# A change to a kernel

A Trainium2 kernel in raw Bass. Each change is traced through the code before it is run; then its result is given, and at the end why.

## The inputs

From the reference program:

~~~python
D_MODEL = 2048
BATCH = 1
SEQ = 256
DEPTH = 2
D_MIX = D_MODEL
ATTN_WIDTH = D_MIX // 2
ATTN_HEAD_DIM = 128
ATTN_HEADS = ATTN_WIDTH // ATTN_HEAD_DIM
ROPE_DIM = ATTN_HEAD_DIM // 4
ROPE_THETA = 500000.0
MOBA_BLOCK = 256
MOBA_TOPK = 3
Q_CHUNK = 16
SSD_WIDTH = D_MIX - ATTN_WIDTH
SSD_HEAD_DIM = 64
SSD_HEADS = SSD_WIDTH // SSD_HEAD_DIM
SSD_GROUPS = 2
SSD_STATE = 128
SSD_CONV = 4
SSD_CHUNK = 128
CONV_DIM = SSD_WIDTH + 2 * SSD_GROUPS * SSD_STATE
IN_DIM = 3 * ATTN_WIDTH + SSD_WIDTH + CONV_DIM + SSD_HEADS
D_FF = 4 * D_MODEL
NORM_EPS = 1e-6
kernel_name = "hymba_moba_ssd_sandwich_trunk"
_drawn_inputs = setup_inputs
def setup_inputs(seed: int = 0) -> dict:
    key = jax.random.key(seed)
    ks = jax.random.split(key, 18)
    f32 = jnp.float32
    def normal(k, shape, scale):
        return jax.random.normal(k, shape, f32) * scale
    def gain(k, shape):
        return 1.0 + 0.05 * jax.random.normal(k, shape, f32)
    x = jax.random.normal(ks[0], (BATCH, SEQ, D_MODEL), f32)
    offset = jax.random.randint(ks[1], (BATCH, 1), 0, 4096, dtype=jnp.int32)
    positions = offset + jnp.arange(SEQ, dtype=jnp.int32)[None, :]
    dt_init = jnp.exp(jax.random.uniform(ks[9], (DEPTH, SSD_HEADS), f32,
                                         math.log(1e-3), math.log(1e-1)))
    dt_bias = dt_init + jnp.log(-jnp.expm1(-dt_init))
    a_log = jnp.log(jax.random.uniform(ks[10], (DEPTH, SSD_HEADS), f32, 1.0, 16.0))
    return {
        "x": x,
        "positions": positions,
        "pre_mix_norm": gain(ks[2], (DEPTH, D_MODEL)),
        "post_mix_norm": gain(ks[3], (DEPTH, D_MODEL)),
        "pre_mlp_norm": gain(ks[4], (DEPTH, D_MODEL)),
        "post_mlp_norm": gain(ks[5], (DEPTH, D_MODEL)),
        "w_in": normal(ks[6], (DEPTH, D_MODEL, IN_DIM), D_MODEL ** -0.5),
        "conv_w": normal(ks[7], (DEPTH, SSD_CONV, CONV_DIM), SSD_CONV ** -0.5),
        "conv_b": normal(ks[8], (DEPTH, CONV_DIM), 0.01),
        "dt_bias": dt_bias,
        "a_log": a_log,
        "d_skip": gain(ks[11], (DEPTH, SSD_HEADS)),
        "attn_out_norm": gain(ks[12], (DEPTH, ATTN_WIDTH)),
        "ssd_out_norm": gain(ks[13], (DEPTH, SSD_WIDTH)),
        "w_out": normal(ks[14], (DEPTH, D_MIX, D_MODEL), D_MIX ** -0.5),
        "w_up": normal(ks[15], (DEPTH, D_MODEL, D_FF), D_MODEL ** -0.5),
        "w_down": normal(ks[16], (DEPTH, D_FF, D_MODEL), D_FF ** -0.5),
    }
def setup_inputs(seed=0):
    import zlib
    import numpy as np
    out = dict(_drawn_inputs(seed))
    spreads = {}
    factors = {'conv_b': 6.096}
    for name, (base, spread) in spreads.items():
        noise = np.random.default_rng([zlib.crc32(name.encode()), seed]).standard_normal(out[name].shape)
        drawn = base * np.exp(spread * noise) if base else spread * noise
        out[name] = __import__('jax').numpy.asarray(drawn.astype(out[name].dtype))
    for name, factor in factors.items():
        out[name] = (out[name] * factor).astype(out[name].dtype)
    return out
~~~

## The kernel

This version passes the check below. Parts that the changes do not touch are left out, as marked.

~~~python
from contextlib import ExitStack
import numpy as np
import concourse.bass as bass
from concourse import mybir
ALU = mybir.AluOpType
ACT = mybir.ActivationFunctionType
AX = mybir.AxisListType
F32 = mybir.dt.float32
F32R = mybir.dt.float32r
I32 = mybir.dt.int32
BF16 = mybir.dt.bfloat16
P = 128
DEPTH, D, SEQ, DFF = 2, 2048, 256, 8192
TT = SEQ // P
KT = D // P
HEADS, DH, ROPE, THETA = 8, 128, 32, 500000.0
HALF = ROPE // 2
AW = HEADS * DH
SH, SP_, SG, SN, TAPS = 16, 64, 2, 128, 4
SW = SH * SP_
CONV = SW + 2 * SG * SN
EPS = 1e-6
NEG = -3e38
RING = 4
CK = 2
# ... lines 26 to 31 stand in the diff
QB = DFF // QUARTERS // CB
NB = B_MLP + QUARTERS * 2 * QB
MIX_SLOTS = B_MLP * NC
COL_Q, COL_K, COL_V, COL_Z, COL_XBC = 0, AW, 2 * AW, 3 * AW, 3 * AW + SW
COL_DT = COL_XBC + CONV
NCT = CONV // P
G_MIX, G_MLP, G_ATTN, G_SSD = 0, KT, 2 * KT, 2 * KT + AW // P
G_TAP = G_SSD + SW // P
G_BIAS = G_TAP + TAPS * NCT
NPRM = G_BIAS + NCT
# ... lines 42 to 59 left out
AD_SSDT = [87, 89, 94, 95]
ATTNT_BANK, SSDT_BANK = [0, 1, 3, 0], [2, 2, 2, 3]
X_SUM, X_MS, X_INV, X_EPS, Y_SUM, Y_MS, Y_INV, A_MS, A_INV, S0_MS, S0_INV, S1_MS, S1_INV = range(13)
NST = 13
# ... lines 64 to 70 stand in the diff
def is_first(q, i):
    return type(q) is int and type(i) is int and q == 0 and i == 0
def leaves(b):
    return NC * (b + 1) + AHEAD - 1
def trunk(nc, x, positions, pre_mix_norm, post_mix_norm, pre_mlp_norm, post_mlp_norm, w_in, conv_w,
          conv_b, dt_bias, a_log, d_skip, attn_out_norm, ssd_out_norm, w_out, w_up, w_down, out):
    ctx = ExitStack()
    with ctx:
        def sb(name, shape, dt=F32):
            return ctx.enter_context(nc.sbuf_tensor(name, shape, dt))
# ... lines 81 to 84 left out
        a_hi = sb("a_hi", [P, KT, SEQ], F32R)
        a_lo = sb("a_lo", [P, KT, SEQ], F32R)
        u_hi = sb("u_hi", [P, KT, SEQ], F32R)
        u_lo = sb("u_lo", [P, KT, SEQ], F32R)
        ybuf = sb("ybuf", [P, TT * D])
        xbcT = sb("xbcT", [P, NCT, SEQ])
        x_tok = sb("x_tok", [P, TT, SW])
        v_tok = sb("v_tok", [P, TT, AW])
        zg = sb("zg", [P, D])
        b_tok = sb("b_tok", [P, SG, SN])
# ... lines 95 to 102 stand in the diff
        cmask = sb("cmask", [P, P], BF16)
        ident_b = sb("ident_b", [P, P], BF16)
        ones = sb("ones", [P, P])
        cosT = sb("cosT", [ROPE, SEQ])
        sinT = sb("sinT", [ROPE, SEQ])
# ... lines 108 to 110 left out
        row = sb("row", [P, 3, SH])
        row_all = sb("row_all", [P, DEPTH + 1, 3, SH])
        minus_half = sb("minus_half", [P, 2])
        freq = sb("freq", [ROPE, 2])
        sq = sb("sq", [P, TT, 4])
        ysq = sb("ysq", [P, TT, 4])
        st = sb("st", [P, NST, TT])
        dts = sb("dts", [P, 8, TT, SH])
        adt_hi = sb("adt_hi", [P, TT, SH], F32R)
        adt_lo = sb("adt_lo", [P, TT, SH], F32R)
        decay = sb("decay", [P, 2, SH])
        mx = sb("mx", [P, 4])
# ... lines 123 to 127 left out
        M = [ctx.enter_context(nc.psum_tensor(f"M{i}", [P, CB], F32)) for i in range(4)]
        qk = ybuf[:, :].rearrange("p (h s) -> p h s", s=SEQ)
        attn = ybuf[:, 0:TT * AW].rearrange("p (h t d) -> p h t d", t=TT, d=DH)
        y = ybuf[:, :].rearrange("p (t n) -> p t n", t=TT)
# ... lines 132 to 147 stand in the diff
        junk = cbm[:, :, :].rearrange("p a n -> p (a n)")
        up_banks = 2 * QB * QUARTERS
        per = dict(
            hi_ready=NB * NC,
            split_done=NB * NC,
            mm_done=NB * NC,
            x_ready=16,
# ... lines 155 to 157 left out
            prm_ready=1, wdt_landed=16, wdt_hi_ready=1, wdt_ready=1,
# ... lines 159 to 162 left out
            sega_hi=8, sega_ready=8, seg_mm=8, sege_ready=8, segm_ready=8, yd_mm=8, yoff_mm=2,
            y_added=4, yoff_mul=2, yoff_added=2,
            rope_swapped=8, rope_mul=8, rope_cos=8, rope_ready=8,
            score_mm=4, nmax_ready=4, probs_ready=4, pt_mm=4, pt_a=4, pt_v=4, pv_mm=4, attn_out=4,
# ... lines 167 to 173 stand in the diff
            dve_chain=DVE_LINKS,
        )
        sem = {n: ctx.enter_context(nc.semaphore(n)) for n in per}
        raw_landed = [ctx.enter_context(nc.semaphore(f"raw_landed{s}")) for s in range(RING)]
        acc_free = [ctx.enter_context(nc.semaphore(f"acc_free{i}")) for i in range(2)]
        names = ["const_step", "const_ready", "ident_ready", "prm_landed", "out_norms_landed", "row_landed", "row_ready", "pos_landed",
# ... lines 180 to 182 left out
        once = {n: ctx.enter_context(nc.semaphore(n)) for n in names}
        def upto(name, l, n):
            return sem[name], l * per[name] + n
        def chunk(b, c):
            return b * NC + c
# ... lines 188 to 191 left out
        def heads8(a, t, g):
            return a[:, t, g * CB:(g + 1) * CB].rearrange("p (h n) -> p h n", h=SH // SG)
        def per_head(a, g):
            n = SH // SG
# ... lines 196 to 199 left out
        def load_x(engine, c):
            engine.dma_start(x_sb[:, :, c * CB:(c + 1) * CB],
                             x[0, :, c * CB:(c + 1) * CB].rearrange("(t p) n -> p t n", p=P))\
                .then_inc(x_landed[c], 16)
        def load_parameters(engine, landed, r0, n, a):
            engine.dma_start(probs[r0:r0 + n, 0:DEPTH * P].rearrange("r (l n) -> r l n", n=P),
                             a.rearrange("l (r n) -> r l n", n=P)).then_inc(once[landed], 16)
        @block.sync
        def _(sp):
            def load(b, c, src):
                sp.wait_ge(sem["split_done"], chunk(b, c) + 1)
                sp.dma_start(raw[:, c % RING].rearrange("p (k n) -> p k n", k=CK),
                             src.rearrange("(k p) n -> p k n", p=P)).then_inc(raw_landed[c % RING], 16)
# ... lines 213 to 219 stand in the diff
                        load_block(l * NB + b0 + i, w_in, l, 0, i * CB + c0)
                with sp.Fori(0, B_MLP - B_OUT) as i:
                    load_block(l * NB + B_OUT + i, w_out, l, 0, i * CB)
                with sp.Fori(0, QUARTERS) as q:
                    with sp.Fori(0, QB) as i:
                        load_block(l * NB + q * (2 * QB) + i + B_MLP, w_up, l, 0, q * (QB * CB) + i * CB)
                    with sp.Fori(0, QB) as i:
                        load_block(l * NB + q * (2 * QB) + i + (B_MLP + QB), w_down, l, q * (QB * CB), i * CB)
            for c in range(AHEAD):
                load(DEPTH * NB, c, w_in[0, c * CK * P:(c + 1) * CK * P, COL_XBC:COL_XBC + CB])
            for c in range(4):
                sp.wait_ge(*upto("x_ready", DEPTH, 2 * (c + 1)))
                for t in range(TT):
                    sp.dma_start(out[0, t * P:(t + 1) * P, c * CB:(c + 1) * CB],
                                 x_sb[:, t, c * CB:(c + 1) * CB]).then_inc(once["out_landed"], 16)
            for s in range(RING):
                sp.wait_ge(raw_landed[s], 16 * (2 * DEPTH * NB + (1 if s < AHEAD else 0)))
            sp.wait_ge(once["out_landed"], 16 * 4 * TT)
        @block.gpsimd
        def _(pool):
            step, ready = once["const_step"], once["const_ready"]
            pool.memset(ident[:], 0.0).then_inc(step, 1)
# ... lines 242 to 245 left out
            pool.affine_select(out=ident[:], in_=ident[:], compare_op=ALU.not_equal, fill=1.0, base=0,
                               pattern=[[-1, P]], channel_multiplier=1).then_inc(once["ident_ready"], 1)
            load_parameters(pool, "out_norms_landed", G_ATTN, AW // P, attn_out_norm)
            load_parameters(pool, "out_norms_landed", G_SSD, SW // P, ssd_out_norm)
# ... lines 250 to 256 stand in the diff
            pool.memset(wdt_w, 0.0).then_inc(step, 1)
            pool.memset(ones[:], 1.0).then_inc(ready, 1)
            pool.memset(convr[:, :, :, 0:TAPS - 1], 0.0).then_inc(ready, 1)
            pool.wait_ge(step, 5)
            pool.affine_select(out=tri[:], in_=tri[:], compare_op=ALU.is_ge, fill=0.0, base=0,
                               pattern=[[1, P]], channel_multiplier=-1).then_inc(ready, 1)
            pool.affine_select(out=low_w, in_=low_w, compare_op=ALU.is_gt, fill=0.0, base=0,
# ... lines 264 to 269 stand in the diff
                pool.dma_start(row_all[:, 0:DEPTH, i], a.partition_broadcast(P)).then_inc(once["row_landed"], 16)
            pool.wait_ge(step, 7)
# ... lines 272 to 279 stand in the diff
            pool.tensor_scalar(cosT[:], tab_turn, -2.0, 1.0, ALU.mult, ALU.add).then_inc(once["table_ready"], 1)
            pool.memset(row_all[:, DEPTH], 0.0).then_inc(once["row_ready"], 1)
            pool.wait_ge(once["row_landed"], 16 * 3)
            pool.tensor_copy(row[:], row_all[:, 0]).then_inc(once["row_ready"], 1)
            pool.wait_ge(once["row_ready"], 2)
            with pool.Fori(0, DEPTH) as l:
                def power(name, n, k_out, k_in, waited, w_n):
# ... lines 287 to 293 stand in the diff
                for i in range(TT * SG):
                    t, g = divmod(i, SG)
                    pool.tensor_tensor(heads8(ys, t, g), heads8(x_tok, t, g), per_head(row[:, 2], g),
# ... lines 297 to 306 left out
                def rope_cos(r):
                    pool.wait_ge(*upto("rope_swapped", l, r + 1))
                    pool.wait_ge(once["table_ready"], 1)
                    pool.tensor_tensor(qk[0:ROPE, 2 * r:2 * r + 2], qk[0:ROPE, 2 * r:2 * r + 2],
                                       cosT[:].unsqueeze(1).broadcast_to([ROPE, 2, SEQ]),
# ... lines 312 to 320 left out
                power("y", 1, Y_INV, Y_MS, "y_ms", 1).then_inc(sem["y_inv"], 1)
                pool.wait_ge(once["prm_copied"], DEPTH)
                pool.wait_ge(*upto("xT_ready", l, 16))
                pool.tensor_copy(row[:].rearrange("p i n -> p (i n)"),
                                 row_all[:].rearrange("p l i n -> p (l i n)")[:, bass.ds(l * (3 * SH) + 3 * SH, 3 * SH)])
                pool.tensor_copy(prm[:], prm_next[:].rearrange("p l n -> p (l n)")[:, bass.ds(l * NPRM, NPRM)])\
                    .then_inc(sem["prm_ready"], 1)
                power("y", 2, Y_INV, Y_MS, "y_ms", 2).then_inc(sem["y_inv"], 1)
        @block.scalar
        def _(act):
            act.dma_start(tab_pos.bitcast(I32), positions[0].partition_broadcast(ROPE))\
# ... lines 332 to 341 stand in the diff
                act.wait_ge(raw_landed[c % RING], (b * (NC // RING) + c // RING + 1) * 16)
                act.wait_ge(sem["mm_done"], chunk(b, c) + 1)
                act.activation(w_hi[:, c % RING], raw[:, c % RING], ACT.Copy).then_inc(sem["hi_ready"], 1)
            round_hi(0, 0)
            act.wait_ge(once["prm_mm"], DEPTH)
            act.activation(prm[:], M[2][:, 0:NPRM], ACT.Copy).then_inc(sem["prm_ready"], 1)
            round_hi(0, 1)
# ... lines 349 to 354 stand in the diff
                def square(in_, total, extra=0):
                    if squares[0] or extra:
                        act.wait_ge(*upto("squared", l, squares[0] + extra))
                    act.activation(junk, in_, ACT.Square, accum_out=total).then_inc(sem["squared"], 1)
                    squares[0] += 1
                def load_gain(gains):
                    act.dma_start(zg[:], gains[bass.ds(l, 1)].rearrange("a n -> (a n)").partition_broadcast(P))\
                        .then_inc(sem["gain_landed"], 16)
                def x_hi(n, j, gain):
                    act.wait_ge(*upto("xT_mm", l, 8 * n + j + 1))
                    for kk in range(2):
                        k = 2 * j + kk
                        ins = act.activation(a_hi[:, k], M[j % 4][:, kk * SEQ:(kk + 1) * SEQ], ACT.Copy,
                                             scale=prm[:, gain + k:gain + k + 1])
                    ins.then_inc(sem["xT_hi"], 1)
                def x_squares(n, c):
                    act.wait_ge(*upto("x_ready", l, 8 * n + 2 * c + 2))
# ... lines 372 to 381 left out
                def to_hi(name, n, j, bank, gain):
                    act.wait_ge(*upto(name + "_mm", l, n))
                    for kk in range(2):
                        k = 2 * j + kk
                        ins = act.activation(u_hi[:, k], M[bank][:, kk * SEQ:(kk + 1) * SEQ], ACT.Copy,
                                             scale=prm[:, gain + k:gain + k + 1])
                    ins.then_inc(sem[name + "_hi"], 1)
                act.wait_ge(*upto("prm_ready", l, 1))
                for slot in range(AHEAD, MIX_SLOTS + AHEAD):
                    b, c = divmod(slot, NC)
# ... lines 392 to 398 stand in the diff
                    if slot == AD_DT:
                        act.wait_ge(*upto("dt_abs", l, 1))
                        act.activation(dts[:, DT_EXP], dts[:, DT_ABS], ACT.Exp, scale=-1.0)\
                            .then_inc(sem["dt_exp"], 1)
                        act.activation(row[:, 1], row[:, 1], ACT.Exp).then_inc(sem["row_exp"], 1)
                    if slot == AD_DECAY:
                        act.wait_ge(*upto("decay_mm", l, 1))
                        act.activation(decay[:].rearrange("p a n -> p (a n)"), M[0][:, 0:2 * SH], ACT.Exp)\
                            .then_inc(sem["decay_ready"], 1)
                    for i in range(3):
                        if slot == leaves(i) + 3:
                            act.wait_ge(*upto("conv_step", l, 16 * (i + 1)))
                            act.activation(xbcT[:, 4 * i:4 * i + 4], xbcT[:, 4 * i:4 * i + 4], ACT.Silu)\
                                .then_inc(sem["silu_ready"], 1)
                    for i in range(TT * SG):
                        if slot == AD_XTOK + i:
                            t, g = divmod(i, SG)
                            act.wait_ge(*upto("xtok_mm", l, i + 1))
                            act.activation(x_tok[:, t, g * CB:(g + 1) * CB], M[i][:], ACT.Copy)\
                                .then_inc(sem["xtok_ready"], 1)
                    if slot == AD_CB:
                        act.wait_ge(*upto("btok_mm", l, 1))
                        act.activation(b_tok[:].rearrange("p g n -> p (g n)"), M[0][:, 0:SG * SN], ACT.Copy)\
                            .then_inc(sem["btok_ready"], 1)
                    if slot == AD_STATE:
                        act.wait_ge(*upto("state_mm", l, 1))
                        act.activation(wk[:, 2], M[0][:], ACT.Copy)
                        act.activation(wk[:, 3], M[3][:], ACT.Copy).then_inc(sem["state_ready"], 1)
# ... lines 427 to 432 left out
                    for p in range(4):
                        if slot == AD_SOFT[p]:
                            act.wait_ge(*upto("nmax_ready", l, p + 1))
                            for hh in range(2):
                                o = hh * 3 * P
                                act.activation(probs[:, o:o + 2 * P], M[0][:, hh * 2 * P:(hh + 1) * 2 * P],
                                               ACT.Exp, bias=mx[:, 2 * hh + 1:2 * hh + 2], scale=DH ** -0.5,
# ... lines 440 to 444 left out
                        if slot == AD_PT[p]:
                            act.wait_ge(*upto("pt_mm", l, p + 1))
                            act.activation(probsT[:, 0:3 * P], M[1][:, 0:3 * P], ACT.Copy).then_inc(sem["pt_a"], 1)
                    for i in range(2):
                        if slot == leaves(B_V + i):
                            act.wait_ge(*through(l, B_V + i))
                            for t in range(TT):
                                act.activation(v_tok[:, t, i * CB:(i + 1) * CB], acc[(B_V + i) % 2][t][:], ACT.Copy,
                                               scale=st[:, X_INV, t:t + 1]).then_inc(acc_free[(B_V + i) % 2], 1)
                    for g in range(SG):
                        if slot == leaves(B_Z + g):
                            act.wait_ge(*through(l, B_Z + g))
                            for t in range(TT):
                                act.activation(zs[:, t, g * CB:(g + 1) * CB], acc[(B_Z + g) % 2][t][:], ACT.Silu,
                                               scale=st[:, X_INV, t:t + 1]).then_inc(acc_free[(B_Z + g) % 2], 1)
# ... lines 460 to 483 left out
                def up_pair(q, i):
                    for j in range(2):
# ... lines 486 to 498 left out
                        for k in range(2):
                            n = q * (2 * QB) + i * 4 + (2 * j + k)
                            act.wait_ge(*upto("u_sq", l, n + 1))
                            act.activation(wk[:, k], acc[1 - j][k][:], ACT.Relu).then_inc(acc_free[1 - j], 1)
# ... lines 503 to 531 left out
        def _(pe):
            pe.wait_ge(once["ident_ready"], 1)
            pe.wait_ge(once["prm_landed"], 16 * 4)
            pe.wait_ge(once["out_norms_landed"], 16 * 2)
            for l in range(DEPTH):
                pe.transpose(M[2 + l][:, 0:NPRM], probs[0:NPRM, l * P:(l + 1) * P], ident[0:NPRM, 0:NPRM])\
                    .then_inc(once["prm_mm"], 1)
            def take(b, c):
                pe.wait_ge(sem["split_done"], RING + 1 + chunk(b, c))
            def token_chunk(c, par, s_hi, s_lo):
                for kk in range(CK):
                    k = c * CK + kk
                    wh, wl = (w[:, c % RING, kk * CB:(kk + 1) * CB] for w in (w_hi, w_lo))
# ... lines 545 to 551 left out
            def feature_chunk(c, par, lo_ready=None):
# ... lines 553 to 556 left out
                if lo_ready:
                    for kk in range(CK):
                        k = c * CK + kk
                        for m in range(CB // P):
                            pe.matmul(o(m), w(w_hi, kk, m), a_hi[:, k], start=(k == 0 and m % 2 == 0), stop=False,
                                      skip_group_check=True)
                            pe.matmul(o(m), w(w_lo, kk, m), a_hi[:, k], start=False, stop=False,
                                      skip_group_check=True)
                    pe.wait_ge(*lo_ready)
                    for kk in range(CK):
                        for m in range(CB // P):
                            ins = pe.matmul(o(m), w(w_hi, kk, m), a_lo[:, c * CK + kk], start=False, stop=False,
# ... lines 569 to 571 left out
                for kk in range(CK):
                    k = c * CK + kk
                    for m in range(CB // P):
                        pe.matmul(o(m), w(w_hi, kk, m), a_hi[:, k], start=(k == 0 and m % 2 == 0), stop=False,
                                  skip_group_check=True)
                        pe.matmul(o(m), w(w_hi, kk, m), a_lo[:, k], start=False, stop=False, skip_group_check=True)
                        ins = pe.matmul(o(m), w(w_lo, kk, m), a_hi[:, k], start=False, stop=(k == KT - 1),
                                        skip_group_check=True)
                ins.then_inc(sem["mm_done"], 1)
            with pe.Fori(0, DEPTH) as l:
                def x_turn(n, j):
                    if j % 2 == 0:
                        pe.wait_ge(*upto("x_ready", l, 8 * n + j + 2))
                    if j >= 4:
                        pe.wait_ge(*upto("xT_ready", l, 8 * n + j - 3))
                    for kk in range(2):
                        for t in range(TT):
                            k = 2 * j + kk
                            ins = pe.transpose(M[j % 4][:, kk * SEQ + t * P:kk * SEQ + (t + 1) * P],
# ... lines 591 to 597 stand in the diff
                    ins.then_inc(sem["diag_mm"], 1)
# ... lines 599 to 608 stand in the diff
                    for t in range(TT):
                        ins = pe.transpose(M[1][:, t * P:(t + 1) * P], dtT[:, t * P:(t + 1) * P], ident[:])
                    ins.then_inc(sem["dt_turned"], 1)
                def decays():
                    pe.wait_ge(*upto("adt_ready", l, 1))
                    pe.wait_ge(*upto("inv_row_ready", l, 1))
                    pe.matmul(M[0][:, 0:SH], low[:].bitcast(F32), dts[:, A_DT, 0], start=True, stop=True)
                    pe.matmul(M[0][:, SH:2 * SH], tri[:], dts[:, A_DT, 1], start=True, stop=True)\
                        .then_inc(sem["decay_mm"], 1)
                def x_tokens(i):
# ... lines 619 to 621 left out
                    for k in range(4):
                        ins = pe.transpose(M[i][:, k * P:(k + 1) * P], xbcT[:, 4 * g + k, t * P:(t + 1) * P],
                                           ident[:])
                    ins.then_inc(sem["xtok_mm"], 1)
                def b_tokens_and_cb():
# ... lines 627 to 629 left out
                    for g in range(SG):
                        ins = pe.transpose(M[0][:, g * P:(g + 1) * P], xbcT[:, nx + g, 0:P], ident[:])
# ... lines 632 to 638 left out
                def states():
                    pe.wait_ge(*upto("btok_ready", l, 1))
                    pe.wait_ge(*upto("xdd_ready", l, 2))
                    for g in range(SG):
                        ins = pe.matmul(M[3 * g][:], b_tok[:, g], wk[:, 2 + g], start=True, stop=True)
# ... lines 644 to 690 left out
                def probs_turn(p):
# ... lines 692 to 696 left out
                    for hh in range(2):
                        for i in range(3):
                            ins = pe.transpose(M[1 + 2 * hh][:, i * P:(i + 1) * P],
                                               probs[:, (3 * hh + i) * P:(3 * hh + i + 1) * P], ident[:])
                    ins.then_inc(sem["pt_mm"], 1)
                def values(p):
# ... lines 703 to 705 left out
                    for hh in range(2):
                        h = 2 * p + hh
                        v0, v1 = (v_tok[:, t, h * DH:(h + 1) * DH] for t in range(TT))
# ... lines 709 to 715 left out
                def attn_turn(j):
# ... lines 717 to 720 left out
                    for kk in range(2):
                        for t in range(TT):
                            ins = pe.transpose(M[ATTNT_BANK[j]][:, kk * SEQ + t * P:kk * SEQ + (t + 1) * P],
                                               attn[:, 2 * j + kk, t, :], ident[:])
                    ins.then_inc(sem["attnT_mm"], 1)
                def ssd_turn(j):
# ... lines 727 to 730 left out
                        pe.wait_ge(*upto("attnT_ready", l, 3))
                    for kk in range(2):
                        for t in range(TT):
                            k = 2 * j + kk
# ... lines 735 to 740 stand in the diff
                    b, c = divmod(slot, NC)
                    if c == 0:
                        pe.wait_ge(*left(l, b, 0))
                    take(l * NB + b, c)
# ... lines 745 to 750 left out
                    elif b < B_OUT:
                        token_chunk(c, b % 2, a_hi, a_lo)
# ... lines 753 to 782 left out
                    if slot in PE_ATTNT:
                        attn_turn(PE_ATTNT.index(slot))
                def up_pair(q, i):
# ... lines 786 to 791 stand in the diff
                        for c in range(NC):
                            take(l * NB + q * (2 * QB) + i * 2 + (B_MLP + j), c)
                            hi_first = first and c == 0
# ... lines 795 to 799 left out
                def down_pair(q, i):
                    for j in range(2):
                        pe.wait_ge(*left(l, B_MLP + QB + j, 0, q * QB + i))
                        for c in range(NC):
# ... lines 804 to 816 left out
        def _(dve):
            dve.memset(mx[:], 0.0).then_inc(sem["split_done"], RING)
            dve.memset(rs[:], 0.0).then_inc(sem["u_sq"], 2)
            tstep = [0]
            def tlink(ins):
                tstep[0] += 1
                ins.then_inc(once["table_step"], 1)
                dve.wait_ge(once["table_step"], tstep[0])
            def split_lo(b, c):
                dve.wait_ge(sem["hi_ready"], chunk(b, c) + 1)
                dve.tensor_tensor(w_lo[:, c % RING], raw[:, c % RING], w_hi[:, c % RING].bitcast(F32),
                                  ALU.subtract).then_inc(sem["split_done"], 1)
# ... lines 829 to 833 left out
            dve.wait_ge(once["ident_ready"], 1)
# ... lines 835 to 837 left out
            dve.wait_ge(once["pos_landed"], 16)
# ... lines 839 to 847 left out
            dve.tensor_scalar(tab_angle, tab_angle, 3.1415925, -3.1415925, ALU.min, ALU.max)\
                .then_inc(once["table_angle"], 1)
            for c in range(AHEAD):
                split_lo(0, c)
            dve.wait_ge(sem["prm_ready"], 1)
            for l in range(DEPTH):
                dve.tensor_copy(prm_next[:, l], M[2 + (l + 1) % DEPTH][:, 0:NPRM]).then_inc(once["prm_copied"], 1)
            with dve.Fori(0, DEPTH) as l:
                links = [0]
                def link(ins):
                    links[0] += 1
                    ins.then_inc(sem["dve_chain"], 1)
                    dve.wait_ge(*upto("dve_chain", l, links[0]))
# ... lines 861 to 868 left out
                def x_mean(squares):
                    dve.wait_ge(*upto("squared", l, squares))
                    link(dve.tensor_reduce(st[:, X_SUM], sq[:], AX.X, ALU.add))
                    dve.tensor_scalar(st[:, X_MS], st[:, X_SUM], 1.0 / D, EPS, ALU.mult, ALU.add)\
                        .then_inc(sem["x_ms"], 1)
                def to_lo(name, n, j, bank, gain):
                    dve.wait_ge(*upto(name + "_hi", l, n))
                    for kk in range(2):
                        k = 2 * j + kk
                        ins = dve.scalar_tensor_tensor(u_lo[:, k], M[bank][:, kk * SEQ:(kk + 1) * SEQ],
                                                       prm[:, gain + k:gain + k + 1], u_hi[:, k].bitcast(F32),
                                                       ALU.mult, ALU.subtract)
                    ins.then_inc(sem[name + "_ready"], 1)
                def y_mean(squares):
                    dve.wait_ge(*upto("squared", l, squares))
                    link(dve.tensor_reduce(st[:, Y_SUM], ysq[:], AX.X, ALU.add))
                    if squares == SQ_Y0:
                        ins = dve.tensor_scalar(st[:, Y_MS], st[:, Y_SUM], 1.0 / D, EPS, ALU.mult, ALU.add)
                    else:
                        ins = dve.scalar_tensor_tensor(st[:, Y_MS], st[:, Y_SUM], 1.0 / D, st[:, X_EPS],
                                                       ALU.mult, ALU.add)
                    ins.then_inc(sem["y_ms"], 1)
                def update_x(n, c):
                    cols = slice(c * CB, (c + 1) * CB)
                    if c == 0:
                        dve.wait_ge(*upto("y_inv", l, n + 1))
                    for t in range(TT):
                        dve.wait_ge(*(upto("y_gained", l, 2 * c + t + 1) if n else left(l, B_OUT + c, t + 1)))
                        dve.scalar_tensor_tensor(x_sb[:, t, cols], y[:, t, cols], st[:, Y_INV, t:t + 1],
                                                 x_sb[:, t, cols], ALU.mult, ALU.add).then_inc(sem["x_ready"], 1)
# ... lines 899 to 906 left out
                    for j in NORM_BEHIND.get(slot, ()):
                        x_lo(n, j, gain)
                def dt_steps():
# ... lines 910 to 917 stand in the diff
                    link(dve.tensor_scalar(dts[:, DT_TMP], dts[:, DT_EXP], 2.0, None, ALU.add))
                    link(dve.reciprocal(dts[:, DT_TMP], dts[:, DT_TMP]))
                    link(dve.tensor_tensor(dts[:, DT_S], dts[:, DT_EXP], dts[:, DT_TMP], ALU.mult))
                    link(dve.tensor_tensor(dts[:, DT_S2], dts[:, DT_S], dts[:, DT_S], ALU.mult))
                    link(dve.tensor_scalar(dts[:, DT], dts[:, DT_S2], 1.0 / 17, None, ALU.mult))
                    for k in (15, 13, 11, 9, 7, 5, 3):
                        link(dve.scalar_tensor_tensor(dts[:, DT], dts[:, DT], 1.0 / k, dts[:, DT_S2],
                                                      ALU.add, ALU.mult))
                    link(dve.scalar_tensor_tensor(dts[:, DT], dts[:, DT], 1.0, dts[:, DT_S], ALU.add, ALU.mult))
                    link(dve.tensor_scalar(dts[:, DT_TMP], dts[:, DT_IN], 0.0, None, ALU.max))
                    link(dve.scalar_tensor_tensor(dts[:, DT], dts[:, DT], 2.0, dts[:, DT_TMP], ALU.mult, ALU.add))
                    dve.wait_ge(*upto("row_exp", l, 1))
                    link(dve.scalar_tensor_tensor(dts[:, A_DT], dts[:, DT], -1.0,
                                                  row[:, 1].unsqueeze(1).broadcast_to([P, TT, SH]),
                                                  ALU.mult, ALU.mult))
                    dve.tensor_copy(adt_hi[:], dts[:, A_DT]).then_inc(sem["adt_hi_ready"], 1)
                    dve.wait_ge(*upto("adt_hi_ready", l, 1))
                    dve.tensor_tensor(adt_lo[:], dts[:, A_DT], adt_hi[:].bitcast(F32), ALU.subtract)\
                        .then_inc(sem["adt_ready"], 1)
                def conv(b, k):
                    n0 = 16 * b + 8 * k
                    dve.wait_ge(*left(l, b, k + 1))
                    for tap in range(TAPS - 1, -1, -1):
                        for m in range(2):
                            ct = 4 * b + 2 * k + m
                            n = n0 + 2 * (TAPS - 1 - tap) + m
                            src = convr[:, k, m, tap:tap + SEQ]
                            wt = prm[:, G_TAP + tap * NCT + ct:G_TAP + tap * NCT + ct + 1]
                            if tap == TAPS - 1:
                                ins = dve.tensor_scalar(xbcT[:, ct], src, wt, prm[:, G_BIAS + ct:G_BIAS + ct + 1],
                                                        ALU.mult, ALU.add)
                            else:
                                dve.wait_ge(*upto("conv_step", l, n - 1))
                                ins = dve.scalar_tensor_tensor(xbcT[:, ct], src, wt, xbcT[:, ct],
                                                               ALU.mult, ALU.add)
# ... lines 953 to 957 left out
                for slot in range(AHEAD, MIX_SLOTS + AHEAD):
                    b, c = divmod(slot, NC)
# ... lines 960 to 967 left out
                    if slot == AD_DIAG:
                        dve.wait_ge(*upto("x_inv", l, 1))
                        for t in range(TT):
# ... lines 971 to 977 stand in the diff
                            dve.wait_ge(*through(l, i))
                            dve.wait_ge(*upto("inv_row_ready", l, 1))
                            for k in range(2):
                                r = (i - B_Q) * 2 + k
                                dst = convr[:, k, :, TAPS - 1:] if i < B_Q else qk[:, 2 * r:2 * r + 2]
# ... lines 983 to 991 left out
                    if slot == AD_XDT:
                        for i in range(TT * SG):
                            t, g = divmod(i, SG)
                            dve.wait_ge(*upto("skip_done", l, i + 1))
                            dve.tensor_tensor(heads8(x_tok, t, g), heads8(x_tok, t, g), per_head(dts[:, DT, t], g),
                                              ALU.mult).then_inc(sem["xdt_ready"], 1)
                    if slot == AD_XDT + 1:
                        dve.wait_ge(*upto("xdt_ready", l, 4))
                        dve.wait_ge(*upto("decay_ready", l, 1))
                        for g in range(SG):
                            dve.tensor_tensor(wk[:, 2 + g].rearrange("p (h n) -> p h n", n=SP_),
                                              heads8(x_tok, 0, g), per_head(decay[:, 0], g), ALU.mult)\
# ... lines 1004 to 1014 left out
                    for j in range(4):
                        if slot == AD_Y[j]:
# ... lines 1017 to 1019 left out
                            dve.tensor_tensor(ysg, ysg, M[3 * g][:], ALU.add).then_inc(sem["y_added"], 1)
                            if t:
# ... lines 1022 to 1027 left out
                                dve.tensor_tensor(ysg, ysg, wk[:, 2 + g], ALU.add).then_inc(sem["yoff_added"], 1)
                    for r in range(8):
# ... lines 1030 to 1037 left out
                        if slot == AD_ROPE[r] + 1:
# ... lines 1039 to 1041 left out
                            dve.tensor_tensor(rot, rot, rope_t, ALU.add).then_inc(sem["rope_ready"], 1)
# ... lines 1043 to 1069 left out
                    for g in range(SG):
# ... lines 1071 to 1078 left out
                        if slot == leaves(B_Z + g) + 1:
                            dve.wait_ge(*upto("squared", l, SQ_S1 if g else SQ_S0))
                            dve.tensor_scalar(st[:, ms], ssq[:, 1 + g], 1.0 / CB, EPS, ALU.mult, ALU.add)\
                                .then_inc(sem["ssd_ms"], 1)
                        if slot == leaves(B_Z + g) + 2:
                            dve.wait_ge(*upto("ssd_inv", l, g + 1))
                            for t in range(TT):
                                ysg = ys[:, t, g * CB:(g + 1) * CB]
                                ins = dve.tensor_scalar(ysg, ysg, st[:, inv, t:t + 1], None, ALU.mult)
                            ins.then_inc(sem["ssd_ready"], 1)
                    for i in range(4):
                        if slot == leaves(B_OUT + i):
                            if i == 0:
                                dve.wait_ge(*upto("gain_landed", l, 16))
# ... lines 1093 to 1104 left out
                def up_pair(q, i):
                    for j in range(2):
                        b = l * NB + q * (2 * QB) + i * 2 + (B_MLP + j)
                        first = j == 0 and is_first(q, i)
                        for c in range(AHEAD, NC + AHEAD):
                            split = (lambda: split_lo(b, c)) if c < NC else (lambda: split_lo(b + 1, c - NC))
                            if first:
# ... lines 1112 to 1125 stand in the diff
                            dve.tensor_tensor(wk[:, 2 + k], wk[:, k], wk[:, k], ALU.mult)\
                                .then_inc(sem["u_sq"], 1)
                            dve.wait_ge(*upto("u_sq", l, n + 3))
                            dve.wait_ge(*upto("u_hi_ready", l, n + 1))
                            k0 = i * 8 + (4 * j + 2 * k)
                            uh, ul = (a[:, k0:k0 + 2] if type(i) is int else a[:, bass.ds(k0, 2)]
                                      for a in (u_hi, u_lo))
                            dve.tensor_tensor(ul.rearrange("p k s -> p (k s)"), wk[:, 2 + k],
                                              uh.rearrange("p k s -> p (k s)").bitcast(F32),
                                              ALU.subtract).then_inc(sem["u_ready"], 1)
                def down_pair(q, i):
                    for j in range(2):
                        b = l * NB + q * (2 * QB) + i * 2 + (B_MLP + QB + j)
                        for c in range(AHEAD, NC):
                            split_lo(b, c)
                        for c in range(AHEAD):
                            split_lo(b + 1, c)
                        dve.wait_ge(sem["mm_done"], RING + chunk(b + 1, 0))
# ... lines 1144 to 1150 stand in the diff
                            dve.tensor_tensor(yp, yp, acc[1 - j][t][:], ALU.add).then_inc(acc_free[1 - j], 1)
                        if last:
                            if n == 0:
                                dve.wait_ge(*upto("gain_landed", l, 32))
                            for t in range(TT):
# ... lines 1156 to 1159 left out
                                dve.tensor_tensor(yp, yp, zg[:, n * CB:(n + 1) * CB], ALU.mult)\
                                    .then_inc(sem["y_gained"], 1)
# ... lines 1162 to 1172 left out
                assert links[0] == DVE_LINKS, links[0]
_INS = ["x", "positions", "pre_mix_norm", "post_mix_norm", "pre_mlp_norm", "post_mlp_norm", "w_in", "conv_w",
        "conv_b", "dt_bias", "a_log", "d_skip", "attn_out_norm", "ssd_out_norm", "w_out", "w_up", "w_down"]
# ... lines 1176 to 1188 left out
~~~

## The check

Each version is built for the chip and then run in the instruction-level simulator with its race detector on. The run must end, and the outputs must be finite and agree with the reference within bounds. A version can fail by a data race, a semaphore race, a deadlock, NaN or inf, wrong values, a read of memory that it has not written, or a refusal by the build. The simulator fills memory that was never written with NaN and refuses most reads of bytes that still belong to an earlier tile.

## Change 1, to the kernel above

~~~diff
--- before.py
+++ after.py
@@ -26,6 +26,7 @@
 CB = 512
 NC = KT // CK
 W = CK * CB
+WARM = 12
 AHEAD = 3
 B_XBC, B_Q, B_K, B_V, B_Z, B_OUT, B_MLP = 0, 3, 5, 7, 9, 11, 15
 QUARTERS = 4
@@ -64,7 +65,7 @@
 DT_IN, DT_ABS, DT_EXP, DT_TMP, DT_S, DT_S2, DT, A_DT = range(8)
 SQ_X0, SQ_S0, SQ_A, SQ_S1, SQ_Y0, SQ_X1 = 8, 10, 12, 14, 22, 30
 SQ_Y1 = SQ_X1 + TT * QB
-DVE_LINKS = 36
+DVE_LINKS = 38
 NORM_PE = {0: (2, 3), 1: (4,), 2: (5,), 3: (6,), 4: (7,)}
 NORM_BEFORE = {AHEAD: (0, 1), AHEAD + 1: (2, 3)}
 NORM_BEHIND = {AHEAD + 2: (4,), AHEAD + 3: (5,), AHEAD + 4: (6,), AHEAD + 5: (7,)}
@@ -95,8 +96,7 @@
         convr = sb("convr", [P, 2, 2, TAPS - 1 + SEQ])
         wk = sb("wk", [P, 4, CB])
         cbm = sb("cbm", [P, TT * SG, P])
-        wdt_hi = sb("wdt_hi", [P, KT * SH + P - SH], F32R)
-        wdt_lo = sb("wdt_lo", [P, KT * SH + P - SH], F32R)
+        wdt_both = sb("wdt_both", [P, 2 * KT * SH + P - 2 * SH], F32R)
         ident = sb("ident", [P, P])
         tri = sb("tri", [P, P])
         low = sb("low", [P, P], F32R)
@@ -132,16 +132,18 @@
         ys = xbcT[:, 0:SW // P, :].rearrange("p a s -> p (a s)").rearrange("p (t n) -> p t n", t=TT)
         zs = zg[:, :].rearrange("p (t n) -> p t n", t=TT)
         rope_t = convr[0:ROPE, 0, :, TAPS - 1:]
-        wdt = wk[:, 3, 0:KT * SH]
+        wdt = wk[:, 3, 0:KT * SH].rearrange("p (k n) -> p k n", n=SH)
         dtT = wk[:, 0, 0:SEQ]
+        wdt_parts = wdt_both[:, 0:2 * KT * SH].rearrange("p (k a n) -> p k a n", a=2, n=SH)
+        wdt_hi, wdt_lo = wdt_parts[:, :, 0], wdt_parts[:, :, 1]
         tab = x_tok[0:ROPE, :, :].rearrange("p t n -> p (t n)")
         tab_f, tab_m = tab[:, 0:HALF], tab[:, HALF:ROPE]
         tab_pos, tab_angle, tab_turn, tab_sin = (tab[:, i * SEQ:(i + 1) * SEQ] for i in range(1, 5))
         seg_hi = [u_hi[:, 2 * i:2 * i + 2].rearrange("p k s -> p (k s)") for i in range(2)]
         seg_lo = [u_lo[:, 2 * i:2 * i + 2].rearrange("p k s -> p (k s)") for i in range(2)]
         seg_e = wk[:, 1]
-        tab_first = x_tok[0:ROPE, 1, 2 * CB - 4:2 * CB]
-        low_w, cmask_w, wdt_w = v_tok[:, 0, 0:P], v_tok[:, 0, P:2 * P], v_tok[:, 0, 2 * P:3 * P - SH]
+        tab_first, tab_last = x_tok[0:ROPE, 1, 2 * CB - 4:2 * CB], x_tok[0:ROPE, 1, 2 * CB - 8:2 * CB - 4]
+        low_w, cmask_w, wdt_w = v_tok[:, 0, 0:P], v_tok[:, 0, P:2 * P], v_tok[:, 0, 2 * P:3 * P - 2 * SH]
         probs = wk[:, 0:2].rearrange("p a n -> p (a n)")
         probsT = wk[:, 2:4].rearrange("p a n -> p (a n)")
         diag = wk[:, 1, 0:SEQ].rearrange("p (t n) -> p t n", t=TT)
@@ -167,7 +169,7 @@
             attn_ms=1, attn_inv=1, attn_ready=1, attnT_mm=4, attnT_hi=4, attnT_ready=4,
             gated=2, ssd_ms=2, ssd_inv=2, ssd_ready=2, ssdT_mm=4, ssdT_hi=4, ssdT_ready=4,
             squared=SQ_Y1,
-            gain_landed=32, y_ms=2, y_inv=2, y_gained=8, y_zero=1,
+            gain_landed=32, y_ms=2, y_inv=2, y_gained=8, y_zero=4,
             u_hi_ready=up_banks,
             u_sq=up_banks,
             u_ready=up_banks,
@@ -213,7 +215,8 @@
             def load_block(b, w, l, r0, c0):
                 for c in range(NC):
                     load(b, c, w[l, bass.ds(r0 + c * CK * P, CK * P), bass.ds(c0, CB)])
-            load_x(sp, 0)
+            load_parameters(sp, "prm_landed", G_TAP, TAPS * NCT, conv_w.rearrange("l k n -> l (k n)"))
+            load_parameters(sp, "prm_landed", G_BIAS, NCT, conv_b)
             with sp.Fori(0, DEPTH) as l:
                 for b0, n, c0 in ((B_XBC, B_Q - B_XBC, COL_XBC), (B_Q, B_OUT - B_Q, COL_Q)):
                     with sp.Fori(0, n) as i:
@@ -250,7 +253,6 @@
             def relay_x(c):
                 pool.wait_ge(x_landed[c], 16)
                 pool.memset(rinv[:, c:c + 1], 0.0).then_inc(sem["x_ready"], 2)
-            relay_x(0)
             pool.memset(tri[:], 1.0).then_inc(step, 1)
             pool.memset(low_w, 1.0).then_inc(step, 1)
             pool.memset(cmask_w, 0.0).then_inc(step, 1)
@@ -264,6 +266,10 @@
                                pattern=[[-1, P]], channel_multiplier=1).then_inc(step, 1)
             pool.affine_select(out=cmask_w, in_=cmask_w, compare_op=ALU.is_ge, fill=NEG, base=0,
                                pattern=[[-1, P]], channel_multiplier=1).then_inc(step, 1)
+            load_x(pool, 1)
+            relay_x(0)
+            for c in range(2, 4):
+                load_x(pool, c)
             for c in range(1, 4):
                 relay_x(c)
             for i, a in enumerate((dt_bias, a_log, d_skip)):
@@ -272,8 +278,7 @@
             pool.tensor_copy(ident_b[:], ident[:]).then_inc(ready, 1)
             pool.tensor_copy(low[:], low_w).then_inc(ready, 1)
             pool.tensor_copy(cmask[:], cmask_w).then_inc(ready, 1)
-            pool.tensor_copy(wdt_hi[:, KT * SH:], wdt_w).then_inc(ready, 1)
-            pool.tensor_copy(wdt_lo[:, KT * SH:], wdt_w).then_inc(ready, 1)
+            pool.tensor_copy(wdt_both[:, 2 * KT * SH:], wdt_w).then_inc(ready, 1)
             pool.wait_ge(once["table_sin"], 2)
             pool.tensor_tensor(tab_turn, tab_sin, tab_sin, ALU.mult).then_inc(step, 1)
             pool.wait_ge(step, 8)
@@ -287,7 +292,7 @@
                     pool.wait_ge(*upto(waited, l, w_n))
                     return pool.tensor_tensor(st[:, k_out], st[:, k_in], minus_half[:], ALU.pow)
                 pool.wait_ge(sem["mm_done"], RING + chunk(l * NB, 0))
-                pool.dma_start(wdt.rearrange("p (k n) -> p k n", n=SH), w_in[bass.ds(l, 1), :, COL_DT:COL_DT + SH]
+                pool.dma_start(wdt, w_in[bass.ds(l, 1), :, COL_DT:COL_DT + SH]
                                .rearrange("a (k p) n -> p (a k) n", p=P)).then_inc(sem["wdt_landed"], 16)
                 power("x_inv", 1, X_INV, X_MS, "x_ms", 1).then_inc(sem["x_inv"], 1)
                 pool.wait_ge(*upto("xtok_ready", l, 4))
@@ -332,10 +337,7 @@
                 .then_inc(once["pos_landed"], 16)
             load_parameters(act, "prm_landed", G_MIX, KT, pre_mix_norm)
             load_parameters(act, "prm_landed", G_MLP, KT, pre_mlp_norm)
-            load_parameters(act, "prm_landed", G_TAP, TAPS * NCT, conv_w.rearrange("l k n -> l (k n)"))
-            load_parameters(act, "prm_landed", G_BIAS, NCT, conv_b)
-            for c in range(1, 4):
-                load_x(act, c)
+            load_x(act, 0)
             act.wait_ge(sem["split_done"], RING)
             act.activation(tab_first, mx[0:ROPE, :], ACT.Sin).then_inc(once["table_sin"], 1)
             def round_hi(b, c):
@@ -349,6 +351,7 @@
             act.wait_ge(once["table_angle"], 1)
             act.activation(sinT[:], tab_angle, ACT.Sin, scale=freq[:, 1:2])
             act.activation(tab_sin, tab_angle, ACT.Sin, scale=0.5).then_inc(once["table_sin"], 1)
+            act.activation(tab_last, mx[0:ROPE, :], ACT.Silu)
             round_hi(0, 2)
             with act.Fori(0, DEPTH) as l:
                 squares = [0]
@@ -392,7 +395,7 @@
                     norm_turn(0, slot, G_MIX, lambda: round_hi(l * NB + b, c))
                     if slot == AD_DIAG:
                         act.wait_ge(*upto("wdt_landed", l, 16))
-                        act.activation(wdt_hi[:, 0:KT * SH], wdt, ACT.Copy).then_inc(sem["wdt_hi_ready"], 1)
+                        act.activation(wdt_hi, wdt, ACT.Copy).then_inc(sem["wdt_hi_ready"], 1)
                     if slot == leaves(0):
                         act.wait_ge(*upto("diag_mm", l, 1))
                         act.activation(inv_row[:], M[0][:, 0:SEQ], ACT.Copy).then_inc(sem["inv_row_ready"], 1)
@@ -591,7 +594,7 @@
                                                x_sb[:, t, k * P:(k + 1) * P], ident[:])
                     ins.then_inc(sem["xT_mm"], 1)
                 def inv_row_and_dt():
-                    pe.wait_ge(once["const_ready"], 8)
+                    pe.wait_ge(once["const_ready"], 7)
                     pe.wait_ge(*upto("diag_ready", l, 1))
                     for t in range(TT):
                         ins = pe.matmul(M[0][:, t * P:(t + 1) * P], ones[:], diag[:, t], start=True, stop=True)
@@ -599,10 +602,9 @@
                     pe.wait_ge(*upto("wdt_ready", l, 1))
                     o = M[1][:, 0:SEQ]
                     for k in range(KT):
-                        wh, wl = (w[:, k * SH:k * SH + P] for w in (wdt_hi, wdt_lo))
-                        pe.matmul(o, wh, a_hi[:, k], start=(k == 0), stop=False)
-                        pe.matmul(o, wh, a_lo[:, k], start=False, stop=False)
-                        ins = pe.matmul(o, wl, a_hi[:, k], start=False, stop=(k == KT - 1))
+                        w = wdt_both[:, k * 2 * SH:k * 2 * SH + P]
+                        pe.matmul(o, w, a_hi[:, k], start=(k == 0), stop=False)
+                        ins = pe.matmul(o, w, a_lo[:, k], start=False, stop=(k == KT - 1))
                     ins.then_inc(sem["dt_mm"], 1)
                 def dt_turn():
                     pe.wait_ge(*upto("dtT_ready", l, 1))
@@ -735,6 +737,10 @@
                             ins = pe.transpose(M[SSDT_BANK[j]][:, kk * SEQ + t * P:kk * SEQ + (t + 1) * P],
                                                ys[:, t, k * P:(k + 1) * P], ident[:])
                     ins.then_inc(sem["ssdT_mm"], 1)
+                def stay_warm():
+                    for _ in range(WARM):
+                        pe.matmul(M[3][:, 0:P], ident[:], ident[:], start=True, stop=True)
+                stay_warm()
                 x_turn(0, 0)
                 x_turn(0, 1)
                 for slot in range(MIX_SLOTS):
@@ -786,6 +792,7 @@
                     for j in range(2):
                         first = j == 0 and is_first(q, i)
                         if first:
+                            stay_warm()
                             x_turn(1, 0)
                             x_turn(1, 1)
                         pe.wait_ge(*left(l, B_MLP + j, 0, q * QB + i))
@@ -910,8 +917,11 @@
                     dve.wait_ge(*upto("dt_turned", l, 1))
                     dve.wait_ge(*upto("x_inv", l, 1))
                     for t in range(TT):
-                        link(dve.scalar_tensor_tensor(dts[:, DT_IN, t], M[1][:, t * P:t * P + SH],
-                                                      st[:, X_INV, t:t + 1], row[:, 0], ALU.mult, ALU.add))
+                        for part in range(2):
+                            src = M[1][:, t * P + part * SH:t * P + (part + 1) * SH]
+                            link(dve.scalar_tensor_tensor(dts[:, DT_IN, t], src, st[:, X_INV, t:t + 1],
+                                                          dts[:, DT_IN, t] if part else row[:, 0],
+                                                          ALU.mult, ALU.add))
                     dve.scalar_tensor_tensor(dts[:, DT_ABS], dts[:, DT_IN], -1.0, dts[:, DT_IN], ALU.mult, ALU.max)\
                         .then_inc(sem["dt_abs"], 1)
                     dve.wait_ge(*upto("dt_exp", l, 1))
@@ -971,7 +981,7 @@
                             ins = dve.tensor_scalar(diag[:, t], ident[:], st[:, X_INV, t:t + 1], None, ALU.mult)
                         ins.then_inc(sem["diag_ready"], 1)
                         dve.wait_ge(*upto("wdt_hi_ready", l, 1))
-                        dve.tensor_tensor(wdt_lo[:, 0:KT * SH], wdt, wdt_hi[:, 0:KT * SH].bitcast(F32), ALU.subtract)\
+                        dve.tensor_tensor(wdt_lo, wdt, wdt_hi.bitcast(F32), ALU.subtract)\
                             .then_inc(sem["wdt_ready"], 1)
                     for i in range(B_V):
                         if slot == leaves(i):
@@ -1112,14 +1122,16 @@
                                 norm_turn(1, c, G_MLP, split)
                             else:
                                 split()
+                            if j == 1 and is_first(q, i) and c >= NC - 1:
+                                dve.wait_ge(*upto("x_ready", l, 16))
+                                n = c - (NC - 1)
+                                dve.memset(ybuf[:, n * 2 * CB:(n + 1) * 2 * CB], 0.0).then_inc(sem["y_zero"], 1)
                         if first:
                             dve.wait_ge(*upto("squared", l, SQ_X1))
                             link(dve.tensor_reduce(st[:, X_SUM], sq[:], AX.X, ALU.add))
                             link(dve.tensor_scalar(st[:, X_MS], st[:, X_SUM], 1.0 / D, EPS, ALU.mult, ALU.add))
                             link(dve.scalar_tensor_tensor(st[:, X_EPS], st[:, X_MS], EPS, st[:, X_MS],
                                                           ALU.mult, ALU.mult))
-                            dve.wait_ge(*upto("x_ready", l, 16))
-                            dve.memset(ybuf[:], 0.0).then_inc(sem["y_zero"], 1)
                         for k in range(2):
                             n = q * (2 * QB) + i * 4 + (2 * j + k)
                             dve.wait_ge(*left(l, B_MLP + j, k + 1, q * QB + i))
@@ -1144,7 +1156,7 @@
                         last = type(q) is int
                         n = 2 * i + j
                         if not last:
-                            dve.wait_ge(*upto("y_zero", l, 1))
+                            dve.wait_ge(*upto("y_zero", l, 4))
                         for t in range(TT):
                             yp = y[:, t, n * CB:(n + 1) * CB] if last else \
                                 y[:, t, bass.ds(i * (2 * CB) + j * CB, CB)]
~~~

### Trace

1. The diff in order.
 - `WARM = 12` is added. `DVE_LINKS` goes from 36 to 38.
 - `wdt_hi` and `wdt_lo` merge into `wdt_both`, of width 2*KT*SH + P - 2*SH. The views `wdt_parts` and `tab_last` are new, `wdt` is reshaped, and `wdt_w` narrows.
 - `y_zero` goes from 1 to 4 per layer.
 - SP loads the conv parameters, and ACT loads x chunk 0. Pool loads x chunks 1 to 3 and relays chunk 0 later.
 - Pool makes one `wdt_both` tail copy instead of two, and the wdt DMA writes the reshaped view.
 - ACT gets an extra Silu into `tab_last`, and `wdt_hi` is written strided.
 - PE: `const_ready` 8 becomes 7, the dt matmuls use interleaved weights, and `stay_warm()` writes `M[3][:, 0:P]` at the layer start and before `x_turn(1, 0)`.
 - DVE: `DT_IN` takes two links per t, `wdt_lo` is strided, `ybuf` is cleared in four parts, and the wait becomes `y_zero` 4.

2. Interleaved weights. With KT=16 and SH=16, the width is 512 + 128 - 32 = 608. For k=0 the slice is 0:128, for k=7 it is 224:352, and for k=15 it is 480:608, so the last one ends exactly at the tensor's edge. The tail 512:608 has 96 columns, and `wdt_w` is `v_tok` columns 256:368 minus 16 more, namely 256:352, also 96. Each slice starts with hi(k) and then lo(k). Output partitions 0:16 gather hi times (a_hi + a_lo), and 16:32 gather lo times the same. Partitions 32 and up hold unused finite products. All three old terms are kept, and lo*a_lo is added. The head is written by ACT (`wdt_hi`) and DVE (`wdt_lo`), and PE waits on `wdt_ready` 1. The tail is written by Pool, covered by `const_ready`.

3. `const_ready` count. The increments are ones, convr, tri, ident_b, low, cmask and the single tail copy: 7. The wait is 7, and it closes.

4. DT_IN. After `dt_turn`, `M[1][:, t*P + part*SH ...]` holds tokens by features, so part 0 is the hi sum and part 1 the lo sum. Part 0 computes hi*X_INV + row0. Part 1 computes lo*X_INV + DT_IN. `link` waits after each, so the same-engine read-after-write that the Trainium skill warns of (the VectorE page, on DRAIN) is covered. Only one tensor input is in PSUM. Links go from 2 to 4, and 36 + 2 = 38 agrees with the assertion.

5. Loading moves. `prm_landed` still receives four DMAs, two from ACT and two from SP, and PE waits for 64. Only the full total meets that wait, so no partial count passes. The four x chunks each have their own `x_landed[c]`: 0 on ACT and 1, 2, 3 on Pool. `relay_x(0)` and then 1 to 3 still add 2 each, 8 in all. No Pool step before the relays waits on anything that PE produces from x: the printed waits are on `step`, which Pool itself raises. No cycle arises.

6. `tab_last`. It spans row t=1, columns 1016:1020 of `x_tok`, flat 2040:2044. The table areas end at flat 1280, and `tab_first` is 2044:2048. The input `mx` was written before `split_done` reached RING, on which ACT waited. The later writer of those bytes is ACT in `x_tok`, behind `xtok_mm`. It closes.

7. y clearing. For j=1, q=i=0, c runs 3 to 10. The condition c >= 7 holds for 7, 8, 9 and 10, with n = 0, 1, 2, 3 and columns 0:1024, 1024:2048, 2048:3072 and 3072:4096. The full 4096 is covered with four increments. `x_ready` 16 is raised by the relays or earlier updates plus `update_x(0, ...)`. The down pass waits for 4. It closes.

8. `stay_warm` at the layer start: is `M[3]` free at l=0? The PE prologue runs `pe.transpose(M[2 + l][:, 0:NPRM], ...)` for l=0 and 1. `M[3]` thus holds the second layer's parameters, in columns 0:NPRM. NPRM = 16 + 16 + 8 + 8 + 48 + 12 = 108. The reader is DVE: `dve.tensor_copy(prm_next[:, l], M[2 + (l + 1) % DEPTH][:, 0:NPRM])`. For l=0 this reads `M[3][:, 0:108]`. It comes after `dve.wait_ge(sem["prm_ready"], 1)`, which needs ACT's copy of `M[2]`, itself behind `prm_mm` 2. DVE also passes three `split_lo` calls first, each needing a weight DMA and an ACT rounding.

9. PE side of the same pair. After the two transposes come only definitions, the loop header, more definitions, and `stay_warm()`. Its body is `pe.matmul(M[3][:, 0:P], ident[:], ident[:], start=True, stop=True)`, twelve times, with no wait. The last PE waits before it are `ident_ready`, `prm_landed` and `out_norms_landed`, all earlier than the transposes. Does anything tie it to `prm_copied`? Pool waits on `prm_copied` much later. The omitted PE stretches before this call lie among the helper bodies. Lines 745 to 750, which could hold such a wait for the old `x_turn(0, 3)` write to `M[3]`, run inside the slot loop, after `stay_warm`. The old `x_turn(0, 0)` and `x_turn(0, 1)` touched only `M[0]` and `M[1]`, so no wait was needed here before.

10. Consequence. PE overwrites columns 0:128 of `M[3]` with the identity, covering all 108 parameter columns, while DVE's read has no order against it. TensorE completes in order after its own transposes, so nothing delays it until DVE has read. If both touch the bank at once, it is also a collision by the Trainium skill's PSUM page. If PE runs first, which the long DVE chain makes likely, `prm_next[:, 0]`, the second layer's gains and taps, becomes identity columns and values go wrong too.

11. The other `stay_warm` calls. At l=1, `M[3]` was last used by the MLP norm turn, whose readers precede the up matmuls through `xT_ready`. Before `x_turn(1, 0)`, `M[3]` was last the `ssdT` bank for j=3. PE's projection must consume that result, though its exact wait is in omitted lines. Neither adds a certain fault.

12. Weighing. Layout, counts, links and clearing all close. The first `stay_warm` write to `M[3]` against DVE's `prm_next` read is unordered on every schedule, and it is met at the start of the run. The race detector should report it before any comparison of outputs. The forecast is a data race on PSUM bank `M[3]`, with wrong values as its secondary effect.

Verdict before the run: it fails with a data race (chance of passing: 4 in 100).

### Result

The version failed with a data race.

~~~text
PsumBankConflict: PSUM bank conflict (core 0): DVE READ(M3) and the earlier PE WRITE(M3) both use PSUM bank 7, partitions 0-31, and nothing orders them: the earlier instruction is PE instruction #14 and engine DVE is only synchronized with PE instructions through #2.
Prior Instruction I-3044 :  PE Matmult out=[dt.float32@M3_set:[[512, 128], [1, 128]]] in=[dt.float32@ident_set:[[128, 128], [1, 128]], dt.float32@ident_set:[[128, 128], [1, 128]]] start_tensor_calc=True stop_tensor_calc=True tile_size=(128, 128) tile_position=(0, 0) 
Current Instruction I-8585 : DVE TensorCopy wait:S[prm_ready]>=1 out=[dt.float32@prm_next_set:[[216, 128], [1, 108]]] in=[dt.float32@M3_set:[[512, 128], [1, 108]]]  update:S[prm_copied]++1
~~~

## Trying a fix

Steps 8 to 10 found this: the message's PE Matmult on `M3` is the first `stay_warm`, and its DVE TensorCopy into `prm_next`, 108 columns, is the unordered reader. PE must wait for `prm_copied`; one wait ahead of the loop also covers `M[2]`.

~~~diff
--- before.py
+++ after.py
@@ -582,4 +582,5 @@
                                         skip_group_check=True)
                 ins.then_inc(sem["mm_done"], 1)
+            pe.wait_ge(once["prm_copied"], DEPTH)
             with pe.Fori(0, DEPTH) as l:
                 def x_turn(n, j):
~~~

Both DVE copies raise `prm_copied`, so the wait for `DEPTH` puts the `M[3]` read before any warming matmul. In the printed lines those copies need only `prm_mm` from PE, raised earlier, so no cycle appears. The later `stay_warm` calls rest on `xT_ready` and `ssdT_ready` waits, likely in left-out lines. The other risk is a fault hidden behind the first, in the new clears or interleaved weights; their counts close, so a pass is likely. Chance of passing: 88 in 100.

The patched version passed the check.

The pass confirms that a wait on `prm_copied` ends the conflict; the patched version was not run on a chip. It cures the fault. In queue order it also holds `x_turn(0, 0)` and `x_turn(0, 1)`, giving up their overlap and the first warm-up's with the copies; for `M[3]` a count of 1 would do. "need only `prm_mm` from PE" leaves out `mm_done`, whose starting count is in left-out lines.

## Why change 1 failed

The rule, from the message and the Trainium skill's PSUM page: accesses of two engines to one bank and quadrant must be ordered. Before the change, PE's first writes in the loop went to `M[0]` and `M[1]`. `M[3]` was next written in the slot loop, likely behind a wait in left-out lines.

A chip would be harmed (not run). Overlapping accesses raise `PSUM_COLLISION` and mostly return wrong data. If PE goes first, which is likely, the copy takes identity columns as layer 1's gains and taps.

The trace in hindsight. Steps 8 to 10 decided it, and they hold. The recounted numbers hold as well: 108 columns, 608 columns, 7 increments, 38 links, four clears at c = 7 to 10. Step 9 guessed at a wait in left-out lines for `x_turn(0, 3)`, and step 11 rested on left-out waits. The patched version keeps the matmuls on `M[3]` at all their places, so its pass also bears out step 11. It bears out the dt layout, the moved loads and the split clear too, as far as the simulator goes.

To carry over. When a write to PSUM is added, such as dummy matmuls to keep TensorE warm, list every access by another engine to the same bank and quadrant that may still be pending, prologue accesses included, and find the wait, direct or through other engines, that orders it against the new write.
